# A change to a kernel

A Trainium2 kernel in Tile. Each change is traced through the code before it is run; then its result is given, and at the end why.

## The inputs

From the reference program:

~~~python
D_MODEL = 1024
BATCH = 1
SEQ = 1024
DEPTH = 2
MLA_HEADS = 6
MLA_Q_RANK = 384
MLA_KV_RANK = 256
MLA_NOPE = 64
MLA_ROPE = 32
MLA_QK = MLA_NOPE + MLA_ROPE
MLA_V = 64
DIFF_HEADS = 4
DIFF_QK = 64
DIFF_V = 2 * DIFF_QK
GQA_HEADS = 6
GQA_KV_HEADS = 2
GQA_GROUP = GQA_HEADS // GQA_KV_HEADS
GQA_DIM = 64
GRID_W = 64
Q_BLOCK = 128
ROPE_THETA = 10000.0
EPS = 1e-6
FFN_HIDDEN = -(-(8 * D_MODEL) // (3 * 256)) * 256
IN_SIZES = [
    MLA_Q_RANK, MLA_KV_RANK, MLA_ROPE,
    DIFF_HEADS * 2 * DIFF_QK, DIFF_HEADS * 2 * DIFF_QK, DIFF_HEADS * DIFF_V,
    GQA_HEADS * GQA_DIM, GQA_KV_HEADS * GQA_DIM, GQA_KV_HEADS * GQA_DIM,
]
IN_WIDTH = sum(IN_SIZES)
IN_OFFSETS = [int(v) for v in np.cumsum(IN_SIZES)[:-1]]
MIX_WIDTH = MLA_HEADS * MLA_V + DIFF_HEADS * DIFF_V + GQA_HEADS * GQA_DIM
kernel_name = "hybrid_mla_diff_axialgqa_encoder"
_drawn_inputs = setup_inputs
def setup_inputs(seed: int = 0) -> dict:
    key = jax.random.key(seed)
    ks = jax.random.split(key, 24)
    L = DEPTH
    return {
        "x": jax.random.normal(ks[0], (BATCH, SEQ, D_MODEL), jnp.float32),
        "attn_norm": _gain(ks[1], (L, D_MODEL)),
        "w_in": _normal(ks[2], (L, D_MODEL, IN_WIDTH), D_MODEL ** -0.5),
        "mla_q_norm": _gain(ks[3], (L, MLA_Q_RANK)),
        "mla_w_uq": _normal(ks[4], (L, MLA_Q_RANK, MLA_HEADS * MLA_QK), MLA_Q_RANK ** -0.5),
        "mla_kv_norm": _gain(ks[5], (L, MLA_KV_RANK)),
        "mla_w_ukv": _normal(ks[6], (L, MLA_KV_RANK, MLA_HEADS * (MLA_NOPE + MLA_V)), MLA_KV_RANK ** -0.5),
        "mla_q_gain": _gain(ks[7], (L, MLA_QK)),
        "mla_k_gain": _gain(ks[8], (L, MLA_QK)),
        "diff_q_gain": _gain(ks[9], (L, DIFF_QK)),
        "diff_k_gain": _gain(ks[10], (L, DIFF_QK)),
        "diff_lq1": _normal(ks[11], (L, DIFF_QK), 0.1),
        "diff_lk1": _normal(ks[12], (L, DIFF_QK), 0.1),
        "diff_lq2": _normal(ks[13], (L, DIFF_QK), 0.1),
        "diff_lk2": _normal(ks[14], (L, DIFF_QK), 0.1),
        "diff_out_gain": _gain(ks[15], (L, DIFF_V)),
        "gqa_q_gain": _gain(ks[16], (L, GQA_DIM)),
        "gqa_k_gain": _gain(ks[17], (L, GQA_DIM)),
        "w_o": _normal(ks[18], (L, MIX_WIDTH, D_MODEL), MIX_WIDTH ** -0.5),
        "ffn_norm": _gain(ks[19], (L, D_MODEL)),
        "w_gate_up": _normal(ks[20], (L, D_MODEL, 2 * FFN_HIDDEN), D_MODEL ** -0.5),
        "w_down": _normal(ks[21], (L, FFN_HIDDEN, D_MODEL), FFN_HIDDEN ** -0.5),
    }
def setup_inputs(seed=0):
    import zlib
    import numpy as np
    out = dict(_drawn_inputs(seed))
    spreads = {}
    factors = {'mla_q_norm': 8.0,
     'mla_kv_norm': 8.0,
     'mla_q_gain': 8.0,
     'mla_k_gain': 8.0,
     'diff_q_gain': 4.562,
     'diff_k_gain': 4.201,
     'diff_lq1': 3.384,
     'diff_out_gain': 4.359,
     'gqa_q_gain': 8.0,
     'gqa_k_gain': 8.0,
     'ffn_norm': 3.144}
    for name, (base, spread) in spreads.items():
        noise = np.random.default_rng([zlib.crc32(name.encode()), seed]).standard_normal(out[name].shape)
        drawn = base * np.exp(spread * noise) if base else spread * noise
        out[name] = __import__('jax').numpy.asarray(drawn.astype(out[name].dtype))
    for name, factor in factors.items():
        out[name] = (out[name] * factor).astype(out[name].dtype)
    return out
~~~

## The kernel

This version passes the check below. Parts that the changes do not touch are left out, as marked.

~~~python
import math
from contextlib import ExitStack
from itertools import zip_longest
import numpy as np
import concourse.bass as bass
import concourse.tile as tile
from concourse import mybir
from concourse._compat import with_exitstack
from concourse.masks import make_identity
F32 = mybir.dt.float32
F32R = mybir.dt.float32r
I32 = mybir.dt.int32
# ... lines 13 to 15 left out
PSUM = bass.MemoryType.PSUM
P = 128
D = 1024
S = 1024
TT = S // P
KT = D // P
L = 2
EPS = 1e-6
HM, QR, KVR, NOPE, ROPE, VM = 6, 384, 256, 64, 32, 64
# ... lines 25 to 29 left out
MIX = HM * VM + HD * 2 * DD + HG * DG
KO = MIX // P
# ... lines 32 to 34 left out
def tables():
# ... lines 36 to 38 left out
        )
        a = pos.astype(np.float32)[:, None] * inv.astype(np.float32)[None, :]
        return np.cos(a).astype(np.float32), np.sin(a).astype(np.float32)
    pos = np.arange(S)
    cm, sm = cs(pos, ROPE)
    cd, sd = cs(pos, DD)
    cr, sr = cs(pos // 64, DG // 2)
    cc, sc = cs(pos % 64, DG // 2)
    t = [cm, cm, -sm, sm], [cd, cd], [-sd, sd], [cr, cr, cc, cc], [-sr, sr, -sc, sc]
    t = [t[0][:2], t[0][2:], *t[1:]]
    t = [np.concatenate(x, axis=1).reshape(TT, P, -1).transpose(1, 0, 2).reshape(P, -1) for x in t]
    return np.ascontiguousarray(np.concatenate(t, axis=1))
T_MLA, T_DIFF, T_GQA = 0, 2 * TT * ROPE, 2 * TT * (ROPE + DD)
@with_exitstack
def encoder(ctx: ExitStack, tc: tile.TileContext, a: dict, out: bass.AP):
    nc = tc.nc
    ve, ac, po, pe, sy = nc.vector, nc.scalar, nc.gpsimd, nc.tensor, nc.sync
    const = ctx.enter_context(tc.tile_pool(name="const", bufs=1))
    lay = ctx.enter_context(tc.tile_pool(name="lay", bufs=2))
    banks = {}
    def psum(t, o):
        if banks:
            banks["pool"].release()
        banks["pool"] = tc.alloc_tile_pool(name="psp", bufs=2, space=PSUM, reuse_waits="tile")
        banks["t"], banks["o"] = t, o
    dram = ctx.enter_context(tc.tile_pool(name="dram", bufs=2, space=bass.MemoryType.DRAM))
    def ps_s(name):
        return banks["pool"].tile([P, 2, 512], F32, tag="s", name=name)
    def ps_t(name):
        return banks["pool"].tile([P, 512], F32, tag="t", name=name, bufs=banks["t"])
    def ps_o(name, n=512):
# ... lines 70 to 78 stand in the diff
    po.memset(ones, 1.0)
    epsd = const.tile([P, 1], F32, name="epsd")
    po.memset(epsd, EPS)
    def f(t):
        return t.bitcast(F32)
    def place(pool, *tags):
        for tag, n, dt, bufs in tags:
            pool.tile([P, n], dt, tag=tag, name=tag, bufs=bufs)
    def split(h, lo, src, hi_eng=None, lo_eng=None):
        (hi_eng or ac.copy)(h, src)
        (lo_eng or ve).tensor_tensor(out=lo, in0=src, in1=f(h), op=ALU.subtract)
    def newton(pool, v, n, tag):
        i = pool.tile([P, n], I32, tag=tag + "i", name="i")
        h = pool.tile([P, n], F32, tag=tag + "h", name="h")
        t = pool.tile([P, n], F32, tag=tag + "t", name="t")
        r = pool.tile([P, n], F32, tag=tag + "r", name="r")
        ve.tensor_scalar(i, v.bitcast(I32), 1, None, ALU.arith_shift_right)
        ve.tensor_scalar(r.bitcast(I32), i, -1, 0x5F3759DF, ALU.mult, ALU.add)
        ve.tensor_scalar(h, v, -0.5, None, ALU.mult)
        for _ in range(3):
            ve.tensor_tensor(out=t, in0=r, in1=r, op=ALU.mult)
            ve.tensor_tensor(out=t, in0=t, in1=h, op=ALU.mult)
            ve.scalar_tensor_tensor(out=r, in0=t, scalar=1.5, in1=r, op0=ALU.add, op1=ALU.mult)
        return r
    def rsq(pool, ssq, n, inv, scale, tag):
        v = pool.tile([P, n], F32, tag=tag + "v", name="v")
        ve.tensor_scalar(v, ssq, inv, EPS, ALU.mult, ALU.add)
        r = newton(pool, v, n, tag)
        if scale != 1.0:
            ve.tensor_scalar(r, r, float(scale), None, ALU.mult)
        return r
    def gain_cols(src, n, name):
        t = lay.tile([P, n], F32, tag=name, name=name)
        sy.dma_start(out=t, in_=src.rearrange("(k p) -> p k", p=P))
        return t
    def mm3(ps, xh, xl, wh, wl, first, last, more=False):
        pe.matmul(ps, xl, wh, start=first, stop=False, skip_group_check=more)
        pe.matmul(ps, xh, wl, start=False, stop=False, skip_group_check=more)
        pe.matmul(ps, xh, wh, start=False, stop=last, skip_group_check=more)
    def layer_gains(l):
        lam_init = 0.8 - 0.6 * math.exp(-0.3 * l)
        g_ffn = gain_cols(a["ffn_norm"][l], KT, "g_ffn")
# ... lines 121 to 123 left out
        sy.dma_start(out=g_do, in_=a["diff_out_gain"][l].unsqueeze(1))
        ve.tensor_scalar_mul(g_do, g_do, 1.0 - lam_init)
        return g_ffn, g_cq, g_ckv, g_do
    def neg_lambda(l):
        lam_init = 0.8 - 0.6 * math.exp(-0.3 * l)
        lq = lay.tile([64, 4], F32, tag="lq", name="lq")
        for i, n in enumerate(("diff_lq1", "diff_lq2", "diff_lk1", "diff_lk2")):
            sy.dma_start(out=lq[:, i : i + 1], in_=a[n][l].unsqueeze(1))
# ... lines 132 to 136 left out
        ac.activation(le, pl_[:, 0:2], AF.Exp)
        nlam = lay.tile([P, 1], F32, tag="nlam", name="nlam")
        ve.tensor_tensor(out=nlam, in0=le[:, 1:2], in1=le[:, 0:1], op=ALU.subtract)
# ... lines 140 to 142 left out
    xpool = tc.alloc_tile_pool(name="x0", bufs=1, side="right", reuse_waits="tile")
    X = xpool.tile([P, TT, D], F32, name="X")
    xin = a["x"][0]
    for l in range(L):
        here, there = ("right", "left") if l % 2 == 0 else ("left", "right")
        qm = dram.tile([2, HM, QK, S], F32, tag="qm", name="qm")
        km = dram.tile([2, HM, QK, S], F32, tag="km", name="km")
        vm = dram.tile([HM, P, TT * 2 * VM], F32, tag="vm", name="vm")
        qd = dram.tile([2, 2 * HD, DD, S], F32, tag="qd", name="qd")
        kd = dram.tile([2, 2 * HD, DD, S], F32, tag="kd", name="kd")
        vd = dram.tile([HD, P, TT * 4 * DD], F32, tag="vd", name="vd")
        qg = dram.tile([2, HG, DG, S], F32, tag="qg", name="qg")
        kg = dram.tile([2, KVG, DG, S], F32, tag="kg", name="kg")
        vg = dram.tile([KVG, P, TT * 2 * DG], F32, tag="vg", name="vg")
        cqd = dram.tile([2, QR, S], F32, tag="cqd", name="cqd")
        ckd = dram.tile([2, KVR, S], F32, tag="ckd", name="ckd")
        od = dram.tile([TT, MIX, 2 * P], F32, tag="od", name="od")
        xnp = tc.alloc_tile_pool(name=f"xn{l}", bufs=1, side=there, reuse_waits="tile")
        bp = tc.alloc_tile_pool(name=f"b{l}", bufs=2, side=there, reuse_waits="tile")
# ... lines 162 to 164 left out
        def weights(src, nk, n, meanwhile=None):
            hs, ls = [], []
            for k0 in range(0, nk, 2):
# ... lines 168 to 170 left out
                raw = bp.tile([P, kn, n], F32, tag="wraw", name="wraw", bufs=2, padded_shape=[P, 2, 384])
                sy.dma_start(out=raw, in_=src[:, k0 : k0 + kn, :])
                h = bp.tile([P, kn, n], F32R, tag="wh", name="wh", bufs=6, padded_shape=[P, 2, 384])
                lo = bp.tile([P, kn, n], F32R, tag="wl", name="wl", bufs=6, padded_shape=[P, 2, 384])
                split(h, lo, raw, lo_eng=ve if meanwhile and k0 % 4 else po)
                hs += [h[:, i, :] for i in range(kn)]
                ls += [lo[:, i, :] for i in range(kn)]
            return hs, ls
        XT = [[xnp.tile([P, KT, 512], F32R, name=f"x{c}{g}") for c in "hl"] for g in (1, 0)][::-1]
        rx = []
        def x_features(g):
            for j in range(KT):
                pt = ps_t("pt") if j % 2 else ps_o("pt")
                for i in range(4):
                    pe.transpose(pt[:, i * P : (i + 1) * P], X[:, 4 * g + i, j * P : (j + 1) * P], ident)
                h, lo = (t[:, j, :] for t in XT[g])
                ac.activation(h, pt, AF.Copy, scale=g_attn[:, j : j + 1])
                ve.scalar_tensor_tensor(
                    out=lo, in0=pt, scalar=g_attn[:, j : j + 1], in1=f(h), op0=ALU.mult, op1=ALU.subtract
                )
        def x_norm(g):
            ssq = [bp.tile([P, 4], F32, tag=f"xssq{c}", name="ssq") for c in range(2)]
            for i in range(4):
                for c in range(2):
                    sq = bp.tile([P, 512], F32, tag=f"tab{c}", name="sq")
                    ac.activation(
                        sq, X[:, 4 * g + i, c * 512 : (c + 1) * 512], AF.Square, accum_out=ssq[c][:, i : i + 1]
# ... lines 198 to 200 left out
        def load_x(g):
            if l == 0:
                for tt in range(4 * g, 4 * g + 4):
                    sy.dma_start(out=X[:, tt, :], in_=xin[tt * P : (tt + 1) * P, :])
        def r_of(tt):
            return rx[tt // 4][:, tt % 4 : tt % 4 + 1]
        g_attn = gain_cols(a["attn_norm"][l], KT, "g_attn")
        load_x(0)
        w_cq = weights(w_in[:, :, C_CQ : C_CQ + QR], KT, QR, lambda: load_x(1))
        x_features(0)
        x_norm(0)
        g_ffn, g_cq, g_ckv, g_do = layer_gains(l)
        def gain_row(name):
            src = a[name][l]
            t = bp.tile([P, src.shape[0]], F32, tag=name, name=name, bufs=1)
            sy.dma_start(out=t, in_=src.partition_broadcast(P))
# ... lines 217 to 220 left out
        krr = bp.tile([P, TT, ROPE], F32, bufs=1, name="krr")
        krs = bp.tile([P, TT, 1], F32, bufs=1, name="krs")
# ... lines 223 to 228 left out
        def project(x, nk, w, n, emit):
            (xh, xl), (wh, wl) = x, w
            for tp in range(TT // 2):
                ps = ps_s("psb")
                for i in range(2):
                    for k in range(nk):
                        mm3(
                            ps[:, i, :n], xh(k, 2 * tp + i), xl(k, 2 * tp + i), wh[k], wl[k],
                            k == 0, k == nk - 1,
                        )
                for i in range(2):
                    emit(2 * tp + i, ps[:, i, :n])
# ... lines 241 to 248 left out
        def tabs(gain, off, width, half):
# ... lines 250 to 257 left out
            for i, g in enumerate((gr, gs)):
                t = bp.tile([P, TT * width], F32, tag=f"tab{i}", name="tab", padded_shape=[P, TT * 64])
                sy.dma_start(
                    out=t, in_=a["tables"][:, off + i * TT * width : off + (i + 1) * TT * width]
                )
                t = t.rearrange("p (t x) -> p t x", x=width)
                ve.tensor_tensor(out=t, in0=t, in1=g.unsqueeze(1).to_broadcast([P, TT, width]), op=ALU.mult)
                out.append(t)
            return out
        def rope(raw, half, C, Sn, dst, tmp):
            shape = list(raw.shape)
            C, Sn = (t.unsqueeze(1).to_broadcast(shape) for t in (C, Sn))
            cut = slice(0, half), slice(half, 2 * half)
            ve.tensor_tensor(out=dst, in0=raw, in1=C, op=ALU.mult)
            for c in range(2):
                ve.tensor_tensor(
                    out=tmp[:, :, cut[c]], in0=raw[:, :, cut[1 - c]], in1=Sn[:, :, cut[c]], op=ALU.mult
# ... lines 275 to 281 left out
        def out_features(g, t, pieces, gains=None):
            for j, (c0, w, rows) in enumerate(pieces):
                pt = ps_t("pt")
                for i in range(4):
                    pe.transpose(pt[:w, i * P : (i + 1) * P], t[:, i, c0 : c0 + w], ident)
                h = bp.tile([P, 512], F32R, tag="sth", name="sth")[:w]
                lo = bp.tile([P, 512], F32R, tag="stl", name="stl")[:w]
                if gains is None:
                    ac.copy(h, pt[:w])
                    ve.tensor_tensor(out=lo, in0=pt[:w], in1=f(h), op=ALU.subtract)
                else:
                    gj = gains[:w, j : j + 1]
                    ac.activation(h, pt[:w], AF.Copy, scale=gj)
                    ve.scalar_tensor_tensor(
                        out=lo, in0=pt[:w], scalar=gj, in1=f(h), op0=ALU.mult, op1=ALU.subtract
                    )
                for part, st in ((0, h), (1, lo)):
                    sy.dma_start(out=rows[part][:, g * 512 : (g + 1) * 512], in_=f(st))
        def finish(g, t, ssq, nh, width, pieces, scaled):
            n = 4 * nh
            r = rsq(bp, ssq.rearrange("p t h -> p (t h)"), n, 1.0 / width, 1.0, "q")
            if scaled:
                rv = r.rearrange("p (t h) -> p t h", h=nh)[:, :, :scaled]
                ve.tensor_scalar(rv, rv, float(width**-0.5), None, ALU.mult)
            tv = t.rearrange("p t (h x) -> p (t h) x", x=width)
            po.tensor_tensor(
                out=tv, in0=tv, in1=r.unsqueeze(2).to_broadcast([P, n, width]), op=ALU.mult
            )
            later.append([LAG, lambda: out_features(g, t, pieces)])
        def rotate64(raw, t, tmp, h0, h1, C, Sn, half, tt):
            for b in range(0, 64, 2 * half):
                rv, tv, mv = (
                    x.rearrange("p (h x) -> p h x", x=64)[:, h0:h1, b : b + 2 * half]
                    for x in (raw, t, tmp)
                )
                rope(rv, half, C[:, tt, b : b + 2 * half], Sn[:, tt, b : b + 2 * half], tv, mv)
        def heads64(col, nh, extra, tables, half, pieces, scaled, emit_extra=None):
            n = nh * 64
            w = weights(w_in[:, :, col : col + n + extra], KT, n + extra)
            state = {}
            def emit(tt, ps):
# ... lines 323 to 325 left out
                raw, tmp, sq = work("raw", n), work("tmp", n), work("sq", n)
                ac.activation(raw, ps[:, :n], AF.Copy, scale=r_of(tt))
                for h0, h1, (C, Sn) in tables:
                    rotate64(raw, t, tmp, h0, h1, C, Sn, half, tt)
                po.tensor_tensor(out=t, in0=t, in1=tmp, op=ALU.add)
                ac.activation(sq, raw, AF.Square)
                ve.tensor_reduce(ssq, sq.rearrange("p (h x) -> p h x", x=64), axis=AX.X, op=ALU.add)
# ... lines 333 to 336 left out
            return project(xn, KT, w, n + extra, emit)
        def emit_v(nh, width, dst, normed=False):
            def emit(tt, ps):
# ... lines 340 to 342 left out
                if normed:
                    split(v[:, :, 0, :], v[:, :, 1, :], pv)
                else:
                    ac.activation(v[:, :, 0, :], pv, AF.Copy, scale=r_of(tt))
                    ve.scalar_tensor_tensor(
                        out=v[:, :, 1, :], in0=pv, scalar=r_of(tt), in1=f(v[:, :, 0, :]),
                        op0=ALU.mult, op1=ALU.subtract,
                    )
                sy.dma_start(
# ... lines 352 to 357 left out
        def down(w, n, keep, gains, dst, extra):
            state = {}
            def emit(tt, ps):
# ... lines 361 to 367 left out
                ac.activation(work("sq", keep), t[:, i, :], AF.Square, accum_out=ssq[:, i : i + 1])
# ... lines 369 to 375 left out
            return project(xn, KT, w, n, emit)
        def latent(src, nk):
            out = []
            for part in range(2):
                tiles = []
                for k in range(nk):
                    for th in range(2):
                        t = ops.tile([P, 512], F32R, tag="ab"[part], name="lat")
                        sy.dma_start(
                            out=f(t), in_=src[part, k * P : (k + 1) * P, th * 512 : (th + 1) * 512]
# ... lines 386 to 389 left out
        def mla_q(c, tables):
# ... lines 391 to 393 left out
            def emit(tt, ps):
                if tt % 4 == 0:
                    state["t"], state["ssq"] = halves(n, 3)
                raw, tmp, sq = work("raw", n), work("tmp", n), work("sq", n)
                ac.copy(raw, ps)
                rv, tv, mv, sv = (
                    x.rearrange("p (h x) -> p h x", x=QK)
                    for x in (raw, state["t"][:, tt % 4, :], tmp, sq)
                )
                po.tensor_tensor(
                    out=tv[:, :, :NOPE], in0=rv[:, :, :NOPE],
                    in1=gq_m[:, :NOPE].unsqueeze(1).to_broadcast([P, 3, NOPE]), op=ALU.mult,
# ... lines 406 to 410 left out
                po.tensor_tensor(
                    out=tv[:, :, NOPE:], in0=tv[:, :, NOPE:], in1=mv[:, :, NOPE:], op=ALU.add
                )
                ac.activation(sq, raw, AF.Square)
                ve.tensor_reduce(state["ssq"][:, tt % 4, :], sv, axis=AX.X, op=ALU.add)
# ... lines 416 to 419 left out
        def mla_kv(c):
# ... lines 421 to 424 left out
            def emit(tt, ps):
# ... lines 426 to 428 left out
                raw, sq = work("raw", 3 * NOPE), work("sq", 3 * NOPE)
                rv, sv = (x.rearrange("p (h x) -> p h x", x=NOPE) for x in (raw, sq))
                tv = state["t"][:, tt % 4, :].rearrange("p (h x) -> p h x", x=QK)
                ssq = state["ssq"][:, tt % 4, :]
                ac.copy(rv, pv[:, :, :NOPE])
                po.tensor_tensor(
                    out=tv[:, :, :NOPE], in0=rv,
                    in1=gk_m[:, :NOPE].unsqueeze(1).to_broadcast([P, 3, NOPE]), op=ALU.mult,
                )
                ve.tensor_copy(tv[:, :, NOPE:], krr[:, tt, :].unsqueeze(1).to_broadcast([P, 3, ROPE]))
                ac.activation(sv, rv, AF.Square)
                ve.tensor_reduce(ssq, sv, axis=AX.X, op=ALU.add)
# ... lines 441 to 446 left out
        def kr_extra(tt, ps):
            raw, tmp = work("krraw", ROPE, ROPE), work("krtmp", ROPE, ROPE)
            ac.activation(raw, ps[:, KVR : KVR + ROPE], AF.Copy, scale=r_of(tt))
            kr = krr[:, tt, :].unsqueeze(1)
            rope(raw.unsqueeze(1), ROPE // 2, tk[0][:, tt, :], tk[1][:, tt, :], kr, tmp.unsqueeze(1))
            po.tensor_tensor(out=kr, in0=kr, in1=tmp.unsqueeze(1), op=ALU.add)
            ac.activation(tmp, raw, AF.Square, accum_out=krs[:, tt, :])
# ... lines 454 to 457 left out
        def diff_v(c):
            w = weights(w_in[:, :, C_DV + 256 * c : C_DV + 256 * (c + 1)], KT, 256)
            return project(xn, KT, w, 256, emit_v(2, P, vd[2 * c : 2 * c + 2]))
# ... lines 461 to 469 left out
        xpool.release()
        ops = tc.alloc_tile_pool(name=f"o{l}", bufs=10, side=here, reuse_waits="tile")
# ... lines 472 to 479 left out
        w_ckv = weights(w_in[:, :, C_CKV : C_CKV + KVR + ROPE], KT, KVR + ROPE)
# ... lines 481 to 491 left out
        bp.release()
        xnp.release()
        def wo_half(c, raws, out):
            for tile_of, ks in raws:
                raw = tile_of().rearrange("p (k x) -> p k x", x=512)[:, : len(ks), :]
                sy.dma_start(
                    out=raw,
# ... lines 499 to 502 left out
                for i in range(len(ks)):
                    h = ops.tile([P, 512], F32R, tag="a", name="woh")
                    lo = ops.tile([P, 512], F32R, tag="b", name="wol")
                    split(h, lo, raw[:, i, :], lo_eng=po if len(out) % 3 == 2 else ve)
                    out.append((h, lo))
# ... lines 508 to 510 left out
        dp = tc.alloc_tile_pool(name=f"d{l}", bufs=2, side=here, reuse_waits="tile")
        pa = tc.alloc_tile_pool(name=f"pa{l}", bufs=2, side=here, reuse_waits="tile")
        os = []
        def o_load(t, tt, ks):
            return sy.dma_start(out=f(t[:, ks, :]), in_=od[tt].rearrange("(k p) c -> p k c", p=P)[:, ks, :])
        def o_tile(pool, tt):
            return pool.tile([P, KO, 2 * P], F32R, tag="o", name="o")
        psum(3, 1)
        with tc.tile_pool(name=f"c{l}", bufs=2, side=there, reuse_waits="tile") as cp:
            QB = 256
            n = QB // P
            def stacked(t, parts, rows, cols):
                for r, src in enumerate(parts):
                    sy.dma_start(out=f(t[r * rows : (r + 1) * rows, :]), in_=src[:, cols])
                return t[: rows * len(parts)]
            def load_k(k, rows, tag):
                out = []
                for i in range(2):
                    orders = [[k[0], k[1]]] if 2 * rows <= P else [[k[0]], [k[1]]]
                    out.append(
                        [
                            stacked(
                                ops.tile([P, 512], F32R, tag=tag, name="k"), o, rows,
                                slice(i * 512, (i + 1) * 512),
# ... lines 535 to 539 left out
            def load_q(q, rows, b, tag, first):
                orders = [[q[0], q[1]], [q[1], q[0]]] if 2 * rows <= P else [[q[0]], [q[1]]]
                cols = slice(b.qb * QB, (b.qb + 1) * QB)
                def tile_():
                    if first:
                        return ops.tile([P, QB], F32R, tag="first", name="q", bufs=6)
                    return cp.tile([P, QB], F32R, tag="q" + tag, name="q", bufs=8 if tag == "a" else 6)
                return [stacked(tile_(), o, rows, cols) for o in orders]
            def v_tiles(src, tag, bufs):
                out = []
                for i in range(src.shape[1] // 1024):
                    t = cp.tile([P, 1024], F32R, tag="v" + tag, name="v", bufs=bufs)
                    sy.dma_start(out=f(t), in_=src[:, i * 1024 : (i + 1) * 1024])
                    out.append(t)
                return out
            def soft(q, k, i):
                ps = ps_s("sc")
                cut = slice(i * P, (i + 1) * P)
                for half, kk in enumerate(k):
                    products = ((1, 0), (0, 1), (0, 0)) if len(kk) == 2 else ((1, 0), (0, 0))
                    for at, (x, y) in enumerate(products):
                        pe.matmul(
                            ps[:, half, :], q[x][:, cut], kk[y], start=at == 0, stop=at == len(products) - 1
# ... lines 563 to 567 left out
                ve.tensor_reduce(nm, pf, axis=AX.X, op=ALU.max, negate=True)
                ac.activation(p, pf, AF.Exp, bias=nm, accum_out=s)
# ... lines 570 to 574 left out
            def spread(p, ph, pl, i):
                for b in range(2):
                    if b:
                        yield
                    pt = ps_t("ptc")
                    for k in range(4):
                        pe.transpose(
                            pt[:, k * P : (k + 1) * P], p[:, (4 * b + k) * P : (4 * b + k + 1) * P], ident
                        )
                    pv = pt.rearrange("p (k q) -> p k q", q=P)
                    h = ph[:, 4 * b : 4 * b + 4, i * P : (i + 1) * P]
                    ac.copy(h, pv)
                    ve.tensor_tensor(
                        out=pl[:, 4 * b : 4 * b + 4, i * P : (i + 1) * P], in0=pv, in1=f(h),
                        op=ALU.subtract,
                    )
            def save(o, rows, row0, q0):
# ... lines 592 to 594 left out
                split(t[:, :, 0, :], t[:, :, 1, :], ov, lo_eng=po)
                sy.dma_start(
# ... lines 597 to 599 left out
            class Single:
# ... lines 601 to 609 left out
                def front(self, b, i):
                    p, s = soft(b.q, self.kk, i)
                    r = recip(s)
                    po.tensor_scalar(p, p, r, 1.0, ALU.mult, ALU.mult)
                    yield p
                def products(self, b):
                    for k in range(TT):
# ... lines 617 to 619 left out
                def finish(self, b, ps):
                    t = cp.tile([64, QB], F32, tag="os", name="ot", bufs=1)
                    ac.copy(t, ps[64:128, :])
# ... lines 623 to 625 left out
            class Diff:
# ... lines 627 to 629 left out
                def load(self):
# ... lines 631 to 633 left out
                    self.vv = [
                        t[:, k * 2 * P : (k + 1) * 2 * P].rearrange("p (c x) -> p c x", c=2)
                        for t in v_tiles(vd[self.h], "a", 3)
                        for k in range(TT // 2)
# ... lines 638 to 643 left out
                def front(self, b, i):
# ... lines 645 to 651 left out
                    po.tensor_scalar(c, s0, nlam, 1.0, ALU.mult, ALU.mult)
                    po.tensor_scalar(b.es[:, i : i + 1], s0, s0, EPS, ALU.mult, ALU.mult)
                    po.tensor_scalar(p1, p1, c, r1, ALU.mult, ALU.mult)
                    po.tensor_tensor(out=p0, in0=p0, in1=p1, op=ALU.add)
                    yield p0
                def products(self, b):
                    for k in range(TT):
# ... lines 659 to 661 left out
                def finish(self, b, ps):
                    o = cp.tile([P, QB], F32, tag="oo", name="oo", bufs=3)
                    sq = cp.tile([P, QB], F32, tag="osq", name="osq")
                    ac.copy(o, ps)
                    ac.activation(sq, o, AF.Square)
# ... lines 667 to 673 left out
                    ve.scalar_tensor_tensor(
                        out=v, in0=pm[:, :n], scalar=1.0 / P, in1=b.es, op0=ALU.mult, op1=ALU.add
# ... lines 676 to 680 left out
                    for i in range(n):
                        po.tensor_scalar(dg[:, i * P : (i + 1) * P], ident, r[:, i : i + 1], 1.0, ALU.mult, ALU.mult)
                    for _ in range(3):
                        yield
                    pb = ps_t("pb")[:, :QB]
                    pe.matmul(pb, ones, dg, start=True, stop=True)
                    ve.scalar_tensor_tensor(
                        out=o, in0=o, scalar=g_do, in1=pb, op0=ALU.mult, op1=ALU.mult
# ... lines 689 to 702 left out
            def stream(heads):
# ... lines 704 to 707 left out
                for j, b in enumerate(blocks):
# ... lines 709 to 745 left out
            at = 0
            def one_spread():
                if not spreads and lagging:
                    b, i = lagging.pop(0)
                    if i == 0:
                        pool = pa if b.head.tag == "a" else cp
                        b.ph = pool.tile([P, TT, QB], F32R, tag="ph" + b.head.tag, name="ph")
                        b.pl = pool.tile([P, TT, QB], F32R, tag="pl" + b.head.tag, name="pl")
                    spreads.append((b, i, spread(b.p.pop(i), b.ph, b.pl, i), 0))
                if spreads:
                    b, i, parts, half = spreads.pop()
                    next(parts, None)
                    if not half:
                        spreads.append((b, i, parts, 1))
                    elif i == n - 1:
                        m = list(b.head.products(b))
                        products.extend((b, x, y, j == 0, j == len(m) - 1) for j, (x, y) in enumerate(m))
            wo = []
            OL = 6
            WO_AT = (14, 12, 10, 7, 5, 3)
            def p_raw():
                return cp.tile([P, S], F32, tag="p", name="raw", bufs=7)
            wo_parts = wo_half(0, [(p_raw, ks) for ks in ((3, 4), (5, 6), (7, 8), (0, 1), (9,), (2,))], wo)
            while lagging or spreads or products or ends:
                done = front()
                whole = done is not False and not (fronts or twice[0])
                twice[0] = done is False
                if done is not False:
                    if at == total - OL:
                        pa.release()
                        dq = tc.alloc_tile_pool(name=f"dq{l}", bufs=3, side=here, reuse_waits="tile")
                        for tt in range(5):
                            os.append(o_tile(dp if tt < 2 else dq, tt))
                            o_load(os[tt], tt, slice(0, LATE))
                    if total - at in WO_AT:
                        next(wo_parts, None)
                    at += 1
                    for e in list(ends):
                        if next(e, ends) is ends:
                            ends.remove(e)
                value_products(9 if whole else 6)
# ... lines 787 to 803 stand in the diff
            if tp < 3:
                os.append(o_scratch(tp))
                o_load(os[5 + tp], 5 + tp, slice(0, KO))
            sy.dma_start(
                out=X[:, 2 * tp : 2 * tp + 2, :],
                in_=xin[2 * tp * P : 2 * (tp + 1) * P, :].rearrange("(t p) d -> p t d", p=P),
            )
        def mix(ps, o, w):
            for i in range(KO):
                mm3(ps, o[:, i, :P], o[:, i, P:], *w[i], i == 0, i == KO - 1)
        def add(ps, tt, c):
            cs = slice(c * 512, (c + 1) * 512)
# ... lines 816 to 822 stand in the diff
        dp.release()
        dp = tc.alloc_tile_pool(name=f"e{l}", bufs=2, side=here, reuse_waits="tile")
        np_ = tc.alloc_tile_pool(name=f"n{l}", bufs=2, side=there, reuse_waits="tile")
        w_gu = a["w_gate_up"][l].rearrange("(k p) (g n) -> p g k n", p=P, g=2)
        def gate_raw(ft):
            raw = gr.tile([P, 2, KT, P], F32, tag="graw", name="graw")
            for g in range(2):
                sy.dma_start(out=raw[:, g, :, :], in_=w_gu[:, g, :, ft * P : (ft + 1) * P])
            return raw.rearrange("p g k n -> p (g k n)")
        raws = {}
        w = []
        def g_raw():
            return gr.tile([P, 2, KT, P], F32, tag="graw", name="raw").rearrange("p a b c -> p (a b c)")
        for _ in wo_half(1, [(g_raw, ks) for ks in ((3, 4, 5), (6, 7, 8), (0, 1), (9,), (2,))], w):
            pass
        def norm_rows(tts):
            n = len(tts)
            ssq = np_.tile([P, n], F32, tag="nssq", name="ssq")
            for i, tt in enumerate(tts):
                sy.dma_start(out=xd[tt * P : (tt + 1) * P, :], in_=X[:, tt, :])
                junk = np_.tile([P, D], F32, tag="junk", name="junk", bufs=1)
# ... lines 844 to 881 stand in the diff
        def sub(out, x, y, eng=ve):
            eng.tensor_tensor(out=out, in0=x, in1=y, op=ALU.subtract)
        def plus(out, x, y, eng=ve):
# ... lines 885 to 906 stand in the diff
            return tiles
        firsts = {}
        for ft in range(2):
            raw = raws[ft]
            for i, name in enumerate(("A11", "A12")):
# ... lines 912 to 928 stand in the diff
            product(pb, w("A12"), XB["B21"], True)
            plus(p1, pb, p1)
            ac.activation(p1, p1, AF.Silu)
# ... lines 932 to 938 stand in the diff
            product(pa_, w("S2"), XB["T2"], False)
            ac.copy(u2, pa_)
            product(pc, w("S1"), XB["T1"], True)
            product(pa_, w("S3"), XB["T3"], False)
            ac.copy(u3, pa_)
            plus(u3, pc, u3)
            product(pa_, w("A22"), XB["T4"], False)
            ve.tensor_tensor(out=h[:, :512], in0=pa_, in1=p1, op=ALU.mult)
            product(pc, w("S4"), XB["B22"], False)
            plus(u2, pc, u2)
            ac.activation(u2, u2, AF.Silu)
            ve.tensor_tensor(out=h[:, 512:], in0=u2, in1=u3, op=ALU.mult)
            return h
        for k in range(KT // 2):
            token_sums(k)
        for ft in range(2):
            begin(ft, lambda name: firsts[ft, name])
        np_.release()
        xpool.release()
        w0p.release()
        wr = tc.alloc_tile_pool(name=f"wr{l}", bufs=2, side=there, reuse_waits="tile")
        place(wr, ("gh", 512, F32R, 9), ("gl", 512, F32R, 9), ("ws", 2048, F32, 1), ("hs", 2048, F32, 1))
        def gate_weights(ft):
            raw = raws.pop(ft) if ft in raws else gate_raw(ft)
            a11, a12, a21, a22 = (raw[:, i * 512 : (i + 1) * 512] for i in range(4))
            ws = wr.tile([P, 2048], F32, tag="ws", name="ws", bufs=1)
            s1, s2, s3, s4 = (ws[:, i * 512 : (i + 1) * 512] for i in range(4))
            plus(s1, a21, a22)
            sub(s2, s1, a11)
            sub(s3, a11, a21)
            sub(s4, a12, s2)
            out = {}
            of = {"A11": a11, "A12": a12, "S2": s2, "S1": s1, "S3": s3, "A22": a22, "S4": s4}
            for name, src in of.items():
                if (ft, name) in firsts:
                    out[name] = firsts[ft, name]
                    continue
                tiles = [wr.tile([P, 512], F32R, tag="g" + c, name="w" + c, bufs=9) for c in "hl"]
                out[name] = w_split(src, tiles)
            return out
        NP = FT // 2
        hd = dram.tile([7, NP, P, 512], F32, tag="hd", name="hd")
        HB = {b: hd[i] for i, b in enumerate(("A11", "A12", "A22", "S1", "S2", "S3", "S4"))}
        hs = []
        for ft in range(FT):
            ws = gate_weights(ft)
            if ft not in begun:
                begin(ft, lambda name: ws[name])
            hs.append(end(ft, lambda name: ws[name]))
            if ft % 2:
                p, (h1, h2) = ft // 2, hs
                hs = []
                a11, a21, a12, a22 = h1[:, :512], h1[:, 512:], h2[:, :512], h2[:, 512:]
                t = wr.tile([P, 2048], F32, tag="hs", name="hs", bufs=1)
                s1, s2, s3, s4 = (t[:, i * 512 : (i + 1) * 512] for i in range(4))
                plus(s1, a21, a22)
                sub(s2, s1, a11)
                sub(s3, a11, a21)
                sub(s4, a12, s2)
                for b, src in (("A11", a11), ("A12", a12), ("A22", a22), ("S1", s1), ("S2", s2), ("S3", s3), ("S4", s4)):
                    sy.dma_start(out=HB[b][p], in_=src)
        wr.release()
        gr.release()
        xbp.release()
        tp_.release()
# ... lines 1004 to 1031 stand in the diff
            def b_sum(name):
                if name in sums or name[0] == "B":
                    return b_raw(name)
                x, y = {
# ... lines 1036 to 1051 stand in the diff
                ("A11", "B11", "a", True, (0, 0)), ("A12", "B21", "c", True, (0, 0)),
                ("S2", "T2", "a", False, (0, 1)), ("S1", "T1", "c", True, (1, 1)),
                ("S3", "T3", "a", False, (1, 1)), ("A22", "T4", "a", False, (1, 0)),
                ("S4", "B22", "c", False, (0, 1)),
# ... lines 1056 to 1072 stand in the diff
            xin = out[0]
        else:
            xin = dram.tile([S, D], F32, tag="xs", name="xs", bufs=1)
        for tt in range(TT):
            sy.dma_start(out=xin[tt * P : (tt + 1) * P, :], in_=X[:, tt, :])
    xpool.release()
    banks["pool"].release()
_INS = [
    "x", "attn_norm", "w_in", "mla_q_norm", "mla_w_uq", "mla_kv_norm", "mla_w_ukv", "mla_q_gain",
    "mla_k_gain", "diff_q_gain", "diff_k_gain", "diff_lq1", "diff_lk1", "diff_lq2", "diff_lk2",
    "diff_out_gain", "gqa_q_gain", "gqa_k_gain", "w_o", "ffn_norm", "w_gate_up", "w_down",
]
def kernel(**inputs):
    import concourse.bacc as bacc
    from concourse.bass_utils import run_bass_kernel_spmd
    nc = bacc.Bacc("TRN2", target_bir_lowering=False, num_devices=1)
    arrays, aps = {}, {}
    given = {n: np.ascontiguousarray(inputs[n]) for n in _INS}
    given["tables"] = tables()
    for n, v in given.items():
        arrays[f"in_{n}"] = v
        aps[n] = nc.dram_tensor(f"in_{n}", v.shape, F32, kind="ExternalInput").ap()
    out = nc.dram_tensor("out_y", (1, S, D), F32, kind="ExternalOutput").ap()
    with tile.TileContext(nc, schedule_with_timeline_sim=True) as tc:
        encoder(tc, aps, out)
    r = run_bass_kernel_spmd(nc, [arrays], core_ids=[0])
    return r.results[0]["out_y"]
~~~

## The check

Each version is built for the chip and then run in the instruction-level simulator with its race detector on. The run must end, and the outputs must be finite and agree with the reference within bounds. A version can fail by a data race, a semaphore race, a deadlock, NaN or inf, wrong values, a read of memory that it has not written, or a refusal by the build. The simulator fills memory that was never written with NaN and refuses most reads of bytes that still belong to an earlier tile. Tile gives a tile its slot at its first write; tiles of one tag take their slots in the order in which the code first writes them, while other ready work may be reordered; a deadlock over slots is found when the kernel is built.

## Change 1, to the kernel above

~~~diff
--- before.py
+++ after.py
@@ -70,9 +70,11 @@
         return banks["pool"].tile([P, n], F32, tag="o", name=name, bufs=banks["o"])
     def psum_one():
         banks["pool"].release()
-        banks["pool"] = tc.alloc_tile_pool(name="psu", bufs=8, space=PSUM, reuse_waits="tile")
+        banks["pool"] = tc.alloc_tile_pool(name="psu", bufs=3, space=PSUM, reuse_waits="tile")
     def ps_u(name):
         return banks["pool"].tile([P, 512], F32, tag="u", name=name)
+    def ps_v(name):
+        return banks["pool"].tile([P, 512], F32, tag="v", name=name, bufs=5)
     ident = const.tile([P, P], F32, name="ident")
     make_identity(nc, ident)
     ones = const.tile([P, P], F32, name="ones")
@@ -787,17 +789,14 @@
                 for _ in range(2 if whole else 1):
                     one_spread()
         xbp = tc.alloc_tile_pool(name=f"xb{l}", bufs=1, side=there, reuse_waits="tile")
-        BH = xbp.tile([P, 3, KT // 2, 512], F32R, name="BH")
-        BL = xbp.tile([P, 3, KT // 2, 512], F32R, name="BL")
-        B11, B21, B22 = range(3)
+        XB = {b: xbp.tile([P, 2, KT // 2, 512], F32R, name=b) for b in ("B11", "B21", "B22")}
         gr = tc.alloc_tile_pool(name=f"gr{l}", bufs=2, side=there, reuse_waits="tile")
         xpool = tc.alloc_tile_pool(name=f"y{l}", bufs=1, side=there, reuse_waits="tile")
         X = xpool.tile([P, TT, D], F32, name="X")
         xd = dram.tile([S, D], F32, tag="xd", name="xd")
         def o_scratch(i):
-            t = (BH if i < 2 else BL).rearrange("p b k t -> p (b k t)")
-            t = t[:, i % 2 * KO * 2 * P : (i % 2 + 1) * KO * 2 * P]
-            return t.rearrange("p (k c) -> p k c", c=2 * P)
+            t = XB[("B11", "B21", "B22")[i]].rearrange("p c k t -> p (c k t)")
+            return t[:, : KO * 2 * P].rearrange("p (k c) -> p k c", c=2 * P)
         for tt in range(5):
             o_load(os[tt], tt, slice(LATE, KO))
         for tp in range(TT // 2):
@@ -816,7 +815,7 @@
             ve.tensor_tensor(out=X[:, tt, cs], in0=ps, in1=X[:, tt, cs], op=ALU.add)
         psum_one()
         for tt in range(TT):
-            ps = ps_u("psd")
+            ps = ps_u("psd") if tt % 2 else ps_v("psd")
             mix(ps, os[tt], wo)
             add(ps, tt, 0)
         dq.release()
@@ -844,38 +843,36 @@
                 ac.activation(junk, X[:, tt, :], AF.Square, accum_out=ssq[:, i : i + 1])
             r = rsq(np_, ssq, n, 1.0 / D, 1.0, "n")
             for i, tt in enumerate(tts):
-                po.tensor_scalar(X[:, tt, :], X[:, tt, :], r[:, i : i + 1], 1.0, ALU.mult, ALU.mult)
+                ve.tensor_scalar(X[:, tt, :], X[:, tt, :], r[:, i : i + 1], 1.0, ALU.mult, ALU.mult)
         def features(g, j):
-            pt = ps_u("pt")
+            pt = ps_v("pt")
             for i in range(4):
                 pe.transpose(pt[:, i * P : (i + 1) * P], X[:, 4 * g + i, j * P : (j + 1) * P], ident)
             return pt
         def block_split(b, j, pt, k):
-            h = BH[:, b, k, :]
+            h = XB[b][:, 0, k, :]
             ac.activation(h, pt, AF.Copy, scale=g_ffn[:, j : j + 1])
             ve.scalar_tensor_tensor(
-                out=BL[:, b, k, :], in0=pt, scalar=g_ffn[:, j : j + 1], in1=f(h), op0=ALU.mult, op1=ALU.subtract
+                out=XB[b][:, 1, k, :], in0=pt, scalar=g_ffn[:, j : j + 1], in1=f(h), op0=ALU.mult, op1=ALU.subtract
             )
         for tt in range(TT):
-            o = o_scratch(tt - 2) if 2 <= tt < 6 else o_tile(dp, tt)
+            o = o_scratch(tt - 2) if 2 <= tt < 5 else o_tile(dp, tt)
             load = o_load(o, tt, slice(0, KO))
             if tt in (4, 6):
                 with tc.issue_after(load.ins):
                     raws[tt // 2 - 2] = gate_raw(tt // 2 - 2)
-            ps = ps_u("psd")
+            ps = ps_u("psd") if tt % 2 else ps_v("psd")
             mix(ps, o, w)
             add(ps, tt, 1)
             if tt % 2:
                 norm_rows([tt - 1, tt])
                 if tt == 5:
                     for j in range(KT):
-                        block_split(B11 if j < 4 else B21, j, features(0, j), j % 4)
+                        block_split("B11" if j < 4 else "B21", j, features(0, j), j % 4)
         dp.release()
         ops.release()
-        T1, T2, T3, T4 = range(4)
         xtp = tc.alloc_tile_pool(name=f"xt{l}", bufs=1, side=here, reuse_waits="tile")
-        TH = xtp.tile([P, 4, KT // 2, 512], F32R, name="TH")
-        TL = xtp.tile([P, 4, KT // 2, 512], F32R, name="TL")
+        XB |= {t: xtp.tile([P, 2, KT // 2, 512], F32R, name=t) for t in ("T2", "T1", "T3", "T4")}
         tp_ = tc.alloc_tile_pool(name=f"tp{l}", bufs=2, side=here, reuse_waits="tile")
         place(tp_, ("p1", 512, F32, 2), ("u2", 512, F32, 2), ("u3", 512, F32, 2), ("h", S, F32, 3))
         w0p = tc.alloc_tile_pool(name=f"w0{l}", bufs=2, side=here, reuse_waits="tile")
@@ -885,22 +882,24 @@
             eng.tensor_tensor(out=out, in0=x, in1=y, op=ALU.add)
         def token_sums(k):
             x, y = (tp_.tile([P, 2, 512], F32, tag="h", name="tok", bufs=3) for _ in range(2))
-            t1, t2, t4, b22 = x[:, 0, :], x[:, 1, :], y[:, 0, :], y[:, 1, :]
-            t3 = tp_.tile([P, 512], F32, tag="u2", name="t3")
+            t1, t2, t3, t4 = x[:, 0, :], x[:, 1, :], y[:, 0, :], y[:, 1, :]
+            b11 = tp_.tile([P, 512], F32, tag="u2", name="b11")
+            b12 = tp_.tile([P, 512], F32, tag="u3", name="b12")
+            j = k + KT // 2
+            g1, g2 = g_ffn[:, k : k + 1], g_ffn[:, j : j + 1]
+            def less(out, pt, g, x):
+                ve.scalar_tensor_tensor(out=out, in0=pt, scalar=g, in1=x, op0=ALU.mult, op1=ALU.subtract)
+            ac.activation(b11, features(0, k), AF.Copy, scale=g1)
             pt = features(1, k)
-            ac.activation(t3, pt, AF.Copy, scale=g_ffn[:, k : k + 1])
-            j = k + KT // 2
+            less(t1, pt, g1, b11)
+            ac.activation(b12, pt, AF.Copy, scale=g1)
             pt = features(1, j)
-            block_split(B22, j, pt, k)
-            ac.activation(b22, pt, AF.Copy, scale=g_ffn[:, j : j + 1])
-            sub(t1, t3, f(BH[:, B11, k, :]))
-            sub(t1, t1, f(BL[:, B11, k, :]))
-            sub(t2, b22, t1)
-            sub(t3, b22, t3)
-            sub(t4, f(BH[:, B21, k, :]), t2)
-            plus(t4, t4, f(BL[:, B21, k, :]))
-            for t, src in ((slice(T1, T3), x), (T3, t3), (T4, t4)):
-                split(TH[:, t, k, :], TL[:, t, k, :], src)
+            less(t2, pt, g2, t1)
+            less(t3, pt, g2, b12)
+            block_split("B22", j, pt, k)
+            less(t4, features(0, j), g2, t2)
+            for t, src, eng in (("T2", t2, po), ("T1", t1, po), ("T3", t3, po), ("T4", t4, ve)):
+                split(XB[t][:, 0, k, :], XB[t][:, 1, k, :], src, lo_eng=eng)
         def w_split(raw, tiles):
             h, lo = tiles
             split(h, lo, raw)
@@ -912,17 +911,13 @@
                 tiles = [w0p.tile([P, 512], F32R, tag=f"{c}{i}", name="w" + c) for c in "hl"]
                 firsts[ft, name] = w_split(raw[:, i * 512 : (i + 1) * 512], tiles)
         def product(ps, w, x, start):
-            (wh, wl), (xh, xl) = w, x
+            (wh, wl), (xh, xl) = w, (x[:, 0], x[:, 1])
             for k in range(KT // 2):
                 cut = slice(k * P, (k + 1) * P)
                 mm3(ps, wh[:, cut], wl[:, cut], xh[:, k, :], xl[:, k, :], start and k == 0, k == KT // 2 - 1, not start)
-        def xblock(h, lo, b):
-            return h[:, b], lo[:, b]
-        XB = {b: xblock(BH, BL, i) for i, b in enumerate(("B11", "B21", "B22"))}
-        XB |= {b: xblock(TH, TL, i) for i, b in enumerate(("T1", "T2", "T3", "T4"))}
         begun = {}
         def begin(ft, w):
-            pa_, pb = ps_u("psa"), ps_u("psb2")
+            pa_, pb = ps_u("psa"), ps_v("psb2")
             p1 = tp_.tile([P, 512], F32, tag="p1", name="p1")
             product(pa_, w("A11"), XB["B11"], True)
             ac.copy(p1, pa_)
@@ -932,7 +927,7 @@
             begun[ft] = pa_, p1
         def end(ft, w):
             pa_, p1 = begun.pop(ft)
-            pc = ps_u("psc")
+            pc = ps_v("psc")
             u2 = tp_.tile([P, 512], F32, tag="u2", name="u2")
             u3 = tp_.tile([P, 512], F32, tag="u3", name="u3")
             h = tp_.tile([P, S], F32, tag="h", name="h", bufs=3)
@@ -1004,28 +999,23 @@
         xtp.release()
         xpool = tc.alloc_tile_pool(name=f"x{l + 1}", bufs=1, side=there, reuse_waits="tile")
         X = xpool.tile([P, TT, D], F32, name="X")
-        for tp in range(TT // 2):
-            sy.dma_start(
-                out=X[:, 2 * tp : 2 * tp + 2, :],
-                in_=xd[2 * tp * P : 2 * (tp + 1) * P, :].rearrange("(t p) d -> p t d", p=P),
-            )
-        fp = tc.alloc_tile_pool(name=f"f{l}", bufs=2, side=there, reuse_waits="tile")
-        NC = 4
-        place(
-            fp, ("t", NC * 512, F32, 2), ("ar", NC * 512, F32, 2), ("br", NC * 512, F32, 5),
-            ("ah", NC * 512, F32R, 2), ("al", NC * 512, F32R, 2), ("bh", NC * 512, F32R, 2), ("bl", NC * 512, F32R, 2),
-        )
+        fp = tc.alloc_tile_pool(name=f"f{l}", bufs=1, side=there, reuse_waits="tile")
+        op_ = tc.alloc_tile_pool(name=f"g{l}", bufs=1, side=here, reuse_waits="tile")
+        NC, SETS = 4, 3
+        place(fp, *((t, NC * 512, F32, b) for t, b in (("t", 2), ("ar0", 1), ("b1", 1), ("br", 4), ("ar1", 1))))
+        place(op_, *((f"{t}{i}", NC * 512, F32R, 1) for i in range(SETS) for t in ("ah", "al", "bh", "bl")))
+        at = 0
         w_d = a["w_down"][l].rearrange("(n two p) d -> two p n d", two=2, p=P)
         for p0 in range(0, NP, NC):
             n = min(NC, NP - p0)
-            def tile_(tag, dt=F32, bufs=2):
-                t = fp.tile([P, NC * 512], dt, tag=tag, name=tag, bufs=bufs)
+            def tile_(pool, tag, dt=F32, bufs=1):
+                t = pool.tile([P, NC * 512], dt, tag=tag, name=tag, bufs=bufs)
                 return t[:, : n * 512].rearrange("p (n c) -> p n c", c=512)
             sums = {}
             def b_raw(name):
                 if name not in sums:
                     i, c = int(name[1]) - 1, int(name[2]) - 1
-                    t = tile_("br", bufs=5)
+                    t = tile_(fp, "b1") if name == "B11" else tile_(fp, "br", bufs=4)
                     sy.dma_start(out=t, in_=w_d[i, :, p0 : p0 + n, c * 512 : (c + 1) * 512])
                     sums[name] = t
                 return sums[name]
@@ -1036,16 +1026,16 @@
                     "T1": ("B12", "B11"), "T2": ("B22", "T1"), "T3": ("B22", "B12"), "T4": ("B21", "T2")
                 }[name]
                 x, y = b_sum(x), b_sum(y)
-                t = tile_("t")
+                t = tile_(fp, "t", bufs=2)
                 sub(t, x, y)
                 sums[name] = t
                 return t
             def operand(tag, raw):
-                h, lo = tile_(tag + "h", F32R), tile_(tag + "l", F32R)
+                h, lo = (tile_(op_, f"{tag}{c}{at % SETS}", F32R) for c in "hl")
                 split(h, lo, raw)
                 return h, lo
             def a_raw(name):
-                t = tile_("ar")
+                t = tile_(fp, f"ar{at % 2}")
                 sy.dma_start(out=t, in_=HB[name][p0 : p0 + n].rearrange("n p c -> p n c"))
                 return t
             steps = (
@@ -1056,17 +1046,25 @@
             )
             acc = {}
             for an, bn, bank, start, (row, c) in steps:
-                (ah, al), (bh, bl) = operand("a", a_raw(an)), operand("b", b_sum(bn))
+                raw = a_raw(an), b_sum(bn)
+                for tp in {0: (0, 1), 1: (2,), 2: (3,)}.get(at, ()):
+                    sy.dma_start(
+                        out=X[:, 2 * tp : 2 * tp + 2, :],
+                        in_=xd[2 * tp * P : 2 * (tp + 1) * P, :].rearrange("(t p) d -> p t d", p=P),
+                    )
+                (ah, al), (bh, bl) = operand("a", raw[0]), operand("b", raw[1])
+                at += 1
                 cs = slice(c * 512, (c + 1) * 512)
                 for tt in range(TT // 2):
                     if start:
-                        acc[bank, tt] = ps_u("psy")
+                        acc[bank, tt] = ps_u("psy") if bank == "a" and tt < 3 else ps_v("psy")
                     ps = acc[bank, tt]
                     tok = slice(tt * P, (tt + 1) * P)
                     for i in range(n):
                         mm3(ps, ah[:, i, tok], al[:, i, tok], bh[:, i, :], bl[:, i, :], start and i == 0, i == n - 1, not start)
                     x = X[:, tt + TT // 2 * row, cs]
                     plus(x, ps, x)
+        op_.release()
         fp.release()
         psum(2, 2)
         if l == L - 1:
~~~

### Trace

1. The diff, hunk by hunk.
   - PSUM helpers: the pool goes from 8 slots of tag `u` to 3 of `u` plus 5 of a new tag `v`.
   - `XB`: three tiles `[P, 2, 4, 512]` named B11, B21, B22 replace `BH` and `BL`, and `o_scratch(i)` maps to tile i.
   - First mix loop: `psd` alternates between `v` (even tt) and `u` (odd tt).
   - `norm_rows` scales on `ve`. `features` takes `v`. Scratch covers tt 2 to 4, and tt 5 goes to `dp`.
   - T tiles: one tile per block. `token_sums` is rewritten, with `b11` in tag `u2` and `b12` in tag `u3`.
   - `product`, `begin`, `end`: operands come from `x[:, 0]` and `x[:, 1]`; `pb` and `pc` take `v`.
   - Down projection: new pool `op_` with three operand sets, tags `ar0`, `ar1`, `b1`, `br`, late loads of X, and accumulators split over `u` and `v`.

2. PSUM space. A `[P, 512]` F32 tile is 2 KiB, which the Trainium skill's PSUM page gives as one bank of eight. 3 + 5 = 8, so the pool fits exactly.

3. Can the accumulators of the down projection exceed their tags? Step 0 has bank "a": tt 0, 1, 2 take `u` and tt 3 takes `v`. Step 1 has bank "c": four `v`. That makes u = 3 and v = 5. Steps 2 to 6 have start False and reuse `acc`. In the next chunk the new "a" tiles wait for the old ones, last touched at the A22 step, and the new "c" tiles wait for S4. Both come earlier in the code, so there is no cycle.

4. PSUM in gate/up. `begin(0)` and `begin(1)` hold two `u` across `token_sums` and the weight loop; `pb` frees after `p1`. `end(0)` takes `pc` from `v` and frees both. For ft = 2, `begin` takes `u` with one or two others live. For ft = 21 it is the same. Nothing waits on a bank whose release lies later than the waiter.

5. Scratch. KO = 1280 / 128 = 10, so `KO * 2 * P` = 2560 elements of the tile's 4096. First pass: os[5], os[6], os[7] sit in B11, B21, B22. Second pass: tt = 2, 3, 4 load into the same three, each waiting for the first loop's mix of that tile. tt = 5 takes a `dp` slot. The `dp` sequence is 0, 1, 5, 6, 7 over two slots; 5 waits for mix(0), 6 for mix(1), 7 for mix(5), all earlier.

6. Is scratch overwritten too soon? At tt == 5 `block_split` writes B11 and B21, whose last readers are mix(2) and mix(3). B22 is written first in `token_sums`, after mix(4). The reads go through the same tile objects, so the dependency is tracked. The split writes all of `[:, 0, k]` and `[:, 1, k]` for k 0 to 3 before `product` reads them.

7. `gate_raw(0)` is issued after the load of tt 4. That load waits for the first loop's mix(7), which does not need gate weights. The graw slots hold `wo_half(1)` raws, released by splits whose `a`/`b` slots free when the first loop ends. That chain runs one way.

8. `norm_rows` on `ve`: X is SBUF, r is a `[P, 1]` pointer, 1.0 an immediate. In-place overlap is exact rather than shifted, so the Trainium skill's warning about partially overlapping output in the two-port modes does not apply. The preceding `xd` store reads X first and is ordered as a tracked write-after-read. r is written on `ve` as well; the skill warns that the drain alone does not protect this, and the generated semaphores do.

9. Algebra of `token_sums`, with k = 0, j = 4. `t1` = B12 - B11. `b12` = B12. `t2` = B22 - t1. `t3` = B22 - B12. `t4` = B21 - t2. The old code formed B12 - B11, B22 - T1, B22 - B12 and B21 - T2. They agree. `features(0, j)` reads X rows 0 to 3, still the normalised X, since `xpool.release()` comes later. In each `less`, in0 is PSUM and in1 SBUF, so only one tensor input is PSUM. The `po` splits take `t1`, `t2`, `t3` and `f(h)`, all SBUF, as GpSimd requires.

10. Slots of `token_sums`. Tag `h` has 3: k = 0 uses x0, y0; k = 1 uses x1 and y1 waits for x0's splits. First writes go x (`t1`) then y (`t3`), the order of creation. `u2` and `u3` have two slots and one use each per k. The same tags then serve `end`, later in the code.

11. T tiles: untagged with distinct `name`s in a bufs=1 pool. Might they collapse into one slot? The passing `XT` makes four simultaneously live tiles in that very form, so the name separates them. Space: 4 x 16 = 64 KiB as before; B tiles 3 x 16 = 48 KiB as before.

12. Down-projection space. One tile is 4 x 512 x 4 = 8 KiB. `fp`: 2 + 1 + 1 + 4 + 1 = 9 tiles, 72 KiB. `op_`: 12 tiles, 96 KiB. X: 32 KiB. Sum 200 KiB, plus const and lay. The unchanged `wr` phase holds xbp 48, gr 16, wr 52, xtp 64 and tp_ 24, which is 204 KiB with the same const and lay. So 200 KiB fits under the roughly 208 the skill gives. `op_` is on `here`, `fp` is on top of X on `there`, and both are released before the next layer's pools.

13. Down tags. FT = 22, NP = 11, chunks n = 4, 4, 3, and `at` runs 0 to 20. `operand` and `a_raw` read `at` before `at += 1`. Step 3 writes `ah0`, waiting for step 0's matmuls; `ar0` for at = 2 waits for at = 0's split. `b1` frees after T1 is formed in step 2. `br`: B21, B22, B12 use three of four; next B21 takes the fourth, next B22 waits for old B12, last read by T3. `t`: T1, T2, then T3 takes T1's slot after step 3's split, and T4 takes T3's while T2 is live. No request precedes its release.

14. Are X rows loaded before use? at = 0 loads tp 0, 1 (rows 0 to 3), used by steps 0, 1, 2 (row 0). at = 1 loads rows 4, 5 and at = 2 loads rows 6, 7; the first row-1 use is step 3. Each load is traced ahead of its `plus`. `xd` was filled for all eight tt in `norm_rows`. On chunk 2, `at` starts at 7 and the dict gives no reload, so sums are not overwritten. The outer `at` is reset to 0 before the attention loop in each layer.

15. Leftover names: `BH`, `BL`, `TH`, `TL` and integer `T1` or `B11` have no printed use left; XB keys used in `begin` and `end` all exist.

16. Weighing. No fault was met. The riskiest new access is the late load of X rows 4 to 7; the line `{0: (0, 1), 1: (2,), 2: (3,)}` closes it, since row 1 is first used at step 3. The tight 8-bank split and the 200 KiB sum both close by count. The forecast is that the version passes.

Verdict before the run: it passes the check (chance of passing: 90 in 100).

### Result

The version passed the check.

## Why change 1 passed

A near version read memory that it had not written, or went out of bounds:

~~~text
RuntimeError: Attempt to read data for sbuf tensor X_16278 (id: 2653) accessed memory that's potentially conflicting with
  - B11_12160 (line 792, id: 2116)
~~~

From that version to this one:

~~~diff
--- before.py
+++ after.py
@@ -1048,6 +1048,5 @@
             for an, bn, bank, start, (row, c) in steps:
                 raw = a_raw(an), b_sum(bn)
-                if at < 4:
-                    tp = (0, 1, 2, 3)[at]
+                for tp in {0: (0, 1), 1: (2,), 2: (3,)}.get(at, ()):
                     sy.dma_start(
                         out=X[:, 2 * tp : 2 * tp + 2, :],
~~~

The easiest place to break is the late load of X in the down projection. The X tile is new there, its pool and `xbp` both sit on `there`, and the sums read it in place: `plus(x, ps, x)`. Step 0 is `("A11", "B11", "a", True, (0, 0))`, and its loop `for tt in range(TT // 2)` reads X rows 0, 1, 2 and 3. Row 1 of the block grid, X rows 4 to 7, is first read at `("S1", "T1", "c", True, (1, 1))`, where `at` is 3.

The line `{0: (0, 1), 1: (2,), 2: (3,)}` issues rows 0 to 3 at `at` 0, rows 4 and 5 at `at` 1, and rows 6 and 7 at `at` 2. Every row is therefore written in code ahead of its first `plus`.

The near version loaded `tp = (0, 1, 2, 3)[at]`, so at `at` 0 only rows 0 and 1 were written, while step 0 also read rows 2 and 3. Those bytes still belonged to an earlier tile. The message names that pair, a read of X against `B11`; that rows 2 and 3 are the ones read is deduced from the code. The deciding rule, from the check's description, is that most reads of bytes still belonging to an earlier tile are refused, this one among them.

On a chip. No chip run of this version is shown, and a pass in the simulator leaves that open.

The trace in hindsight. The forecast was right. Step 14 decided it: "at = 0 loads tp 0, 1 (rows 0 to 3), used by steps 0, 1, 2".
Step 3 is false in "Steps 2 to 6 have start False and reuse `acc`": step 3, `("S1", "T1", "c", True, (1, 1))`, starts again and takes four new `v` tiles. They can take the slots of step 1's four, whose last use is in step 1, so the count of banks stands.
Step 4 is false in "For ft = 2, `begin` takes `u` with one or two others live": `end(0)` and `end(1)` have popped both entries of `begun` by then, so zero others are live, and zero at ft = 21. It is also false in "hold two `u` across `token_sums`": both `begin` calls come after the loop over `token_sums(k)`. Its conclusion about banks stands.
Step 16 is false in "The riskiest new access is the late load of X rows 4 to 7": the near version broke on step 0, where rows 2 and 3 were unloaded.
The pass settles for the checker the bank split, the 200 KiB sum and that the slots of `br` and `t` do not deadlock.

To carry over. When loads of an accumulator tile are spread over the steps that add into it, list for each step every row its inner loop reads, and check that those rows are loaded at or before that step.
